# A change to a kernel

A Trainium2 kernel in Tile. Each change is traced through the code before it is run; then its result is given, and at the end why.

## The inputs

From the reference program:

~~~python
D_MODEL = 1024
BATCH = 1
SEQ = 512
DEPTH = 1
PLE_DIM = 256
HEAD_DIM = 64
BRANCH_WIDTH = D_MODEL // 2
N_BRANCHES = 3
NSA_HEADS = BRANCH_WIDTH // HEAD_DIM
NSA_KV_GROUPS = 2
NSA_HPG = NSA_HEADS // NSA_KV_GROUPS
NSA_KV_WIDTH = NSA_KV_GROUPS * HEAD_DIM
NSA_GATE_WIDTH = 3 * NSA_HEADS
CMP_BLOCK = 32
CMP_STRIDE = 16
CMP_HIDDEN = 2 * HEAD_DIM
SEL_BLOCK = 64
SEL_TOPK = 16
WINDOW = 512
Q_BLOCK = 128
SG_GROUPS = 8
SG_CHUNK = 128
RWKV_HEADS = BRANCH_WIDTH // HEAD_DIM
DECAY_LORA = 64
AAA_LORA = 64
RK_SHIFT_WIDTH = 3 * BRANCH_WIDTH + DECAY_LORA + AAA_LORA
IN_SIZES = (BRANCH_WIDTH, 6 * NSA_KV_WIDTH, NSA_GATE_WIDTH, BRANCH_WIDTH,
            BRANCH_WIDTH, BRANCH_WIDTH, BRANCH_WIDTH,
            RK_SHIFT_WIDTH, BRANCH_WIDTH, N_BRANCHES * D_MODEL)
N_IN = 7 * BRANCH_WIDTH + 6 * NSA_KV_WIDTH + NSA_GATE_WIDTH + RK_SHIFT_WIDTH + N_BRANCHES * D_MODEL
NORM_EPS = 1e-6
LN_EPS = 1e-5
GN_EPS = 64e-5
MASK_NEG = -1e30
FORCE_BONUS = 1e4
~~~

The reference program's inputs, by name, type and shape:

~~~text
x: float32 [1, 512, 1024]
p: float32 [1, 1, 512, 256]
norm_g: float32 [1, 1024]
w_in: float32 [1, 1024, 9112]
cmp_w1: float32 [1, 2, 32, 64, 128]
cmp_w2: float32 [1, 2, 128, 64]
cmp_pe: float32 [1, 2, 32, 64]
sg_ln_g: float32 [1, 512]
sg_ln_b: float32 [1, 512]
sg_w: float32 [1, 8, 128, 128]
sg_b: float32 [1, 8, 128]
rk_mu: float32 [1, 1664]
rk_w0: float32 [1, 512]
rk_w2: float32 [1, 64, 512]
rk_a0: float32 [1, 512]
rk_a2: float32 [1, 64, 512]
rk_kk: float32 [1, 8, 64]
rk_ka: float32 [1, 8, 64]
rk_rk: float32 [1, 8, 64]
rk_lnx_g: float32 [1, 512]
rk_lnx_b: float32 [1, 512]
w_branch: float32 [1, 3, 512, 1024]
w_o: float32 [1, 1024, 1024]
ple_norm_g: float32 [1, 1024]
w_ple_gate: float32 [1, 1024, 1024]
w_ple_proj: float32 [1, 256, 1024]
final_norm_g: float32 [1024]
~~~

## The kernel

This version passes the check below. Parts that the changes do not touch are left out, as marked.

~~~python
import math
from contextlib import ExitStack
import concourse.bass as bass
import concourse.tile as tile
from concourse import mybir
from concourse.masks import make_identity
from concourse._compat import with_exitstack
F32 = mybir.dt.float32
R = mybir.dt.float32r
BF = mybir.dt.bfloat16
AF = mybir.ActivationFunctionType
OP = mybir.AluOpType
AX = mybir.AxisListType
PSUM = bass.MemoryType.PSUM
NEG = -1e30
WE, NR, NH, NL = 560, 4, 5, 5
NG = 4
XL = "GV"
XB = 4
XP = 3
KL = "V"
KCA = 3
BS = 3
BO = 1
BP = 2
PS = "VVSG"
ATT = (3, 2, 1, 0)
HOLD = (-1,) * 10 + (1, 2, 3, 4, 5, 6)
CH = {("nz", 3): 7, ("nz", 2): 5}
LV = (("su", 0), ("su", 1), ("sv", 0), ("sv", 1))
LA = 1
C0 = math.exp(-0.5)
O_NQ, O_NKC, O_NVC, O_NKS, O_NVS, O_NKW, O_NVW = 0, 512, 640, 768, 896, 1024, 1152
O_NZ, O_SU, O_SV, O_SZ, O_RS, O_RZ, O_MG = 1304, 1816, 2328, 2840, 3352, 5016, 5528
def f(ap):
    return ap.bitcast(F32)
@with_exitstack
def hybrid_kernel(ctx, tc, x, p, norm_g, w_in, cmp_w1, cmp_w2, cmp_pe, sg_ln_g, sg_ln_b, sg_w, sg_b,
# ... lines 39 to 41 left out
    V, S, G, PE, SY = nc.vector, nc.scalar, nc.gpsimd, nc.tensor, nc.sync
# ... lines 43 to 45 left out
    const = ctx.enter_context(tc.tile_pool(name="const", bufs=1))
    wp = ctx.enter_context(tc.tile_pool(name="wp", bufs=2))
    kp_ctx = ExitStack()
    keep = kp_ctx.enter_context(tc.tile_pool(name="keep", bufs=1))
    pmm = ctx.enter_context(tc.tile_pool(name="pmm", bufs=2, space=PSUM))
    def mm(o, a, b, start, stop, **kw):
        return PE.matmul(o, a, b, start=start, stop=stop, **kw).ins
    ph_ = {"l": V}
    def wload(segs, nk):
        n = sum(s[2] for s in segs)
        m = nk * n
        raw = wp.tile([128, WE], F32, tag="wr", name="wr", bufs=NR)
        h = wp.tile([128, WE], R, tag="wh", name="wh", bufs=NH)
        l = wp.tile([128, WE], R, tag="wl", name="wl", bufs=NL)
# ... lines 60 to 64 left out
        S.copy(h[:, :m], raw[:, :m])
        ph_["l"].tensor_tensor(l[:, :m], raw[:, :m], f(h[:, :m]), OP.subtract)
        return (h[:, :m].rearrange("p (k n) -> p k n", n=n), l[:, :m].rearrange("p (k n) -> p k n", n=n))
    def wparts(segs, nk):
        per = WE // sum(s[2] for s in segs)
        hs, ls = [], []
        for k0 in range(0, nk, per):
            kn = min(per, nk - k0)
            h, l = wload([(w, c0, cn, k0) for w, c0, cn in segs], kn)
            for k in range(kn):
                hs.append(h[:, k, :])
                ls.append(l[:, k, :])
        return hs, ls
    ident = const.tile([128, 128], F32, name="ident")
    make_identity(nc, ident)
    identb = const.tile([128, 128], BF, name="identb")
    V.tensor_copy(identb, ident)
    trib = const.tile([128, 128], BF, name="trib")
    G.memset(trib, 0.0)
    G.affine_select(out=trib, in_=trib, pattern=[[-1, 128]], compare_op=OP.is_ge, fill=NEG, base=0,
                    channel_multiplier=1)
    cmask = const.tile([128, 4, 32], BF, name="cmask")
    G.memset(cmask, 0.0)
    G.affine_select(out=cmask, in_=cmask, pattern=[[128, 4], [-16, 32]], compare_op=OP.is_ge, fill=NEG,
                    base=-31, channel_multiplier=1)
    rowm = const.tile([128, 1], F32, name="rowm")
    G.memset(rowm, 1.0)
    G.affine_select(out=rowm, in_=rowm, pattern=[[0, 1]], compare_op=OP.is_ge, fill=0.0, base=-31,
                    channel_multiplier=1)
    gmask = const.tile([128, 2, 64], BF, name="gmask")
# ... lines 95 to 99 left out
    smask = const.tile([128, 8, 64], BF, name="smask")
    G.memset(smask, 1.0)
    G.memset(smask[:, :, 0:1], 0.0)
    tri = const.tile([128, 128], BF, name="tri")
    G.memset(tri, 1.0)
    G.affine_select(out=tri, in_=tri, pattern=[[1, 128]], compare_op=OP.is_ge, fill=0.0, base=0,
                    channel_multiplier=-1)
    mhalf = const.tile([128, 32], F32, name="mhalf")
    G.memset(mhalf, -0.5)
    bones = const.tile([128, 128], BF, name="bones")
# ... lines 110 to 112 left out
    hind = const.tile([128, 4, 8], F32, name="hind")
# ... lines 114 to 117 left out
    ng8 = const.tile([8, 128], F32, name="ng8")
    ngp = const.tile([128, 8], F32, name="ngp")
    par = const.tile([128, 128], F32, name="par")
    pcol = {}
    def pc(nm, i=0, n=1):
        return par[:, pcol[nm] + i:pcol[nm] + i + n]
    hp_ctx = ExitStack()
    hp = hp_ctx.enter_context(tc.tile_pool(name="hp", bufs=1, side="right"))
    hH = hp.tile([128, 8, 512], R, name="hH")
    hL = hp.tile([128, 8, 512], R, name="hL")
    def fm_block(c0, n, evac, w=None, srcH=None, srcL=None, nk=8, pool=None):
        hs, ls = wparts([(w_in if w is None else w, c0, n)], nk)
        sH, sL = (hH, hL) if srcH is None else (srcH, srcL)
        ps = pmm.tile([128, 512], F32, tag="mm", name="mm_ps")
        for k in range(nk):
            mm(ps[:n], hs[k], sH[:, k, :], k == 0, False)
            mm(ps[:n], hs[k], sL[:, k, :], False, False)
            mm(ps[:n], ls[k], sH[:, k, :], False, k == nk - 1)
        evac(ps)
    def tm_chunk(segs, srcH, srcL, nk, evac):
        n = sum(s[2] for s in segs)
        hs, ls = wparts(segs, nk)
        for t in range(4):
            ts = slice(t * 128, (t + 1) * 128)
            ps = pmm.tile([128, 512], F32, tag="mm", name="mm_ps")
            for k in range(nk):
                mm(ps[:, :n], srcH[:, k, ts], hs[k], k == 0, False)
                mm(ps[:, :n], srcH[:, k, ts], ls[k], False, False)
                mm(ps[:, :n], srcL[:, k, ts], hs[k], False, k == nk - 1)
            evac(t, ps)
    hcp = []
    xp_ctx = ExitStack()
    xp = xp_ctx.enter_context(tc.tile_pool(name="xp", bufs=1))
    xps = xp_ctx.enter_context(tc.tile_pool(name="xps", bufs=XP, space=PSUM))
    xs_ = xp.tile([128, 4, 1024], F32, name="xs_")
    ssx = xp.tile([128, 4], F32, name="ssx")
    rsx = xp.tile([128, 4], F32, name="rsx")
# ... lines 155 to 158 left out
    pw = pw_ctx.enter_context(tc.tile_pool(name="pw", bufs=1, side="right"))
    prow = pw.tile([128, 128], F32, name="prow")
    G.memset(prow, 0.0)
    row = 0
# ... lines 163 to 179 left out
    for nm, w in (("su", 512), ("sv", 512), ("sz", 512), ("rz", 512), ("nz", 512), ("y1", 512), ("sg", 512)):
        dr[nm] = tc.dram_tile([NG * 128 if nm == "sg" else 512, w], F32, name="dr_" + nm)
    ng_ps = xps.tile([128, 8], F32, tag="par", name="ng_ps", bufs=1)
    PE.transpose(ng_ps, ng8, ident[0:8, 0:8])
    V.tensor_copy(ngp, ng_ps)
    for t in range(4):
        ts = slice(t * 128, (t + 1) * 128)
        sqj = xp.tile([128, 1024], F32, tag="sqj", name="sqj", bufs=2)
        S.activation(sqj, xs_[:, t, :], AF.Square, accum_out=ssx[:, t:t + 1])
# ... lines 189 to 191 left out
        for a in range(2):
            ks = slice(4 * a, 4 * a + 4)
            ps = xps.tile([128, 4, 128], F32, tag="xt", name="xt_ps")
            for k in range(4):
                PE.transpose(ps[:, k, :], xs_[:, t, (4 * a + k) * 128:(4 * a + k + 1) * 128], ident)
            tg = xp.tile([128, 4, 128], F32, tag="tg", name="tg", bufs=XB)
            V.tensor_tensor(tg, ps, ngp[:, 4 * a:4 * a + 4].unsqueeze(2).to_broadcast([128, 4, 128]), OP.mult)
            hcp.append(S.copy(hH[:, ks, ts], tg).ins)
            (V if XL[a] == "V" else G).tensor_tensor(hL[:, ks, ts], tg, f(hH[:, ks, ts]), OP.subtract)
    xp_ctx.close()
    AR = keep.tile([128, 2, 4, 512], F32, name="AR")
    kt_, rt = AR[:, 0], AR[:, 1]
    vt = keep.tile([128, 4, 512], F32, name="vt")
    ph_["l"] = V if KL == "V" else G
    st_ctx = ExitStack()
    stp = st_ctx.enter_context(tc.tile_pool(name="stp", bufs=2))
    kcst = const.tile([128, 2, 2, 32], R, name="kcst")
    vcst = const.tile([128, 2, 128], R, name="vcst")
    hm = const.tile([128, 4], F32, name="hm")
    G.memset(hm, 0.0)
    for hh in range(4):
        G.memset(hm[32 * hh:32 * hh + 32, hh:hh + 1], 1.0)
    cp_ctx = ExitStack()
    cpp = cp_ctx.enter_context(tc.tile_pool(name="cpp", bufs=1))
    cps = cp_ctx.enter_context(tc.tile_pool(name="cps", bufs=1, space=PSUM))
    kc2 = cpp.tile([128, 2, 2, 512], F32, name="kc2")
    G.memset(kc2[64:128, :, :, 496:512], 0.0)
    with tc.issue_after(hcp[KCA]):
        wkc = [wparts([(w_in, O_NKC + 128 * kv, 128)], 8) for kv in range(2)]
    for half in range(2):
        c0 = half * 256
        for kv in range(2):
            hs, ls = wkc[kv]
            ps = pmm.tile([128, 512], F32, tag="mm", name="mm_ps")
            for k in range(8):
                mm(ps[:, :256], hs[k], hH[:, k, c0:c0 + 256], k == 0, False)
                mm(ps[:, :256], hs[k], hL[:, k, c0:c0 + 256], False, False)
                mm(ps[:, :256], ls[k], hH[:, k, c0:c0 + 256], False, k == 7)
            sh = 16 if half else 0
            with tc.issue_after(hcp[-1]):
                for g in range(2):
# ... lines 233 to 236 left out
    pp_ps = cps.tile([128, 128], F32, tag="par", name="par_ps")
# ... lines 238 to 240 left out
    hw = const.tile([128, 3, 4], F32, name="hw")
    V.tensor_scalar(hw[:, 0, :], pc("w0", 0, 4), 0.5, None, op0=OP.mult)
    V.tensor_scalar(hw[:, 1, :], pc("a0", 0, 4), 0.5, None, op0=OP.mult)
    V.tensor_scalar(hw[:, 2, :], pc("ka", 0, 4), 0.5, None, op0=OP.mult)
    omu = const.tile([128, 13], F32, name="omu")
    V.tensor_scalar(omu, pc("mu", 0, 13), -1.0, 1.0, op0=OP.mult, op1=OP.add)
    kam = const.tile([128, 4], F32, name="kam")
    V.tensor_scalar(kam, hw[:, 2, :], -1.0, 1.0, op0=OP.mult, op1=OP.add)
    ph_["l"] = G
    w2t = cpp.tile([128, 2, 128], F32, name="w2t")
# ... lines 251 to 254 left out
    for kv in range(2):
        w1t = cpp.tile([128, 16, 128], F32, tag="w1t", name="w1t", bufs=2)
        for lh in range(2):
            SY.dma_start(w1t[lh * 64:lh * 64 + 64], cmp_w1[0, kv, lh * 16:lh * 16 + 16].rearrange("l d h -> d l h"))
        blk = cpp.tile([128, 16, 64], F32, tag="blk", name="blk", bufs=2)
        src = kc2[:, kv].rearrange("p g (n l) -> p l (g n)", l=16)
        V.tensor_tensor(blk, src, pc("pe", kv * 16, 16).unsqueeze(2).to_broadcast([128, 16, 64]), OP.add)
        w1.append(w1t)
        bl.append(blk)
    hid = cps.tile([128, 128], F32, tag="hid", name="hid")
    for l in range(16):
        for kv in range(2):
            mm(hid[kv * 64:kv * 64 + 64], bl[kv][:, l, :], w1[kv][:, l, :], l == 0, l == 15, skip_group_check=True)
    th = cpp.tile([128, 128], F32, tag="th", name="th")
    S.activation(th, hid, AF.Tanh, scale=0.5)
    V.scalar_tensor_tensor(th, th, 1.0, hid, op0=OP.add, op1=OP.mult)
    slp2 = cps.tile([128, 128], F32, tag="slp", name="slp")
    PE.transpose(slp2, th, ident)
    for kv in range(2):
        slp = slp2[:, kv * 64:kv * 64 + 64]
        sl = cpp.tile([128, 2, 4, 32], F32, tag=f"sl{kv}", name="sl")
        if kv == 0:
            sl = sl[:, 0, 0:2, :].rearrange("p g n -> p (g n)")
            V.tensor_copy(sl, slp)
            pk = cps.tile([128, 64], F32, tag="pk", name="pk")
            mm(pk, w2t[:, 0, :], sl, True, True)
            pk2 = pk.rearrange("p (g n) -> p g n", g=2)
            S.activation(kcst[:, :, 0, :], pk2, AF.Copy, scale=0.5)
            V.scalar_tensor_tensor(kcst[:, :, 1, :], pk2, 0.5, f(kcst[:, :, 0, :]), op0=OP.mult, op1=OP.subtract)
        else:
            V.tensor_copy(sl, slp.rearrange("p (g n) -> p g n", g=2).unsqueeze(2).to_broadcast([128, 2, 4, 32]))
            for g in range(2):
                pk = cps.tile([128, 64], F32, tag="pk", name="pk")
                mm(pk, sl[:, g].rearrange("p a n -> p (a n)"), w2t[:, 1, 0:64], True, True)
                S.activation(vcst[:, g, 0:64], pk, AF.Copy, scale=0.5)
                V.scalar_tensor_tensor(vcst[:, g, 64:128], pk, 0.5, f(vcst[:, g, 0:64]),
                                       op0=OP.mult, op1=OP.subtract)
    sh_ctx = ExitStack()
    shp = sh_ctx.enter_context(tc.tile_pool(name="shp", bufs=1, side="right"))
    wla = shp.tile([128, 512], F32, name="wla")
    Sb = [shp.tile([128, 513], F32, name=f"Sb{i}") for i in range(2)]
    for i in range(2):
        G.memset(Sb[i][:, 0:1], 0.0)
    nsb = [0]
    def rs_block(b):
        def ev_s(ps):
            sb = Sb[nsb[0] % 2]
            nsb[0] += 1
            S.activation(sb[:, 1:513], ps, AF.Copy, scale=pc("mu", b))
            o = (rt, kt_, vt)[b // 4][:, b % 4, :] if b < 12 else wla
            V.scalar_tensor_tensor(o, ps, omu[:, b:b + 1], sb[:, 0:512], op0=OP.mult, op1=OP.add)
        fm_block(O_RS + 128 * b, 128, ev_s)
# ... lines 307 to 310 left out
    rp = rk_ctx.enter_context(tc.tile_pool(name="rp", bufs=1))
    Gt = rp.tile([128, 2, 4, 8, 2, 64], F32, name="Gt")
    SV = rp.tile([128, 8, 2, 4, 64], F32, name="SV")
    BKt = rp.tile([128, 8, 4, 2, 64], F32, name="BKt")
    Dt = rp.tile([128, 4, 8], F32, name="Dt")
# ... lines 316 to 318 left out
    pr = pr_ctx.enter_context(tc.tile_pool(name="pr", bufs=1))
    rps = pr_ctx.enter_context(tc.tile_pool(name="rps", bufs=1, space=PSUM))
    w2H = pr.tile([128, 2, 512], R, name="w2H")
    w2L = pr.tile([128, 2, 512], R, name="w2L")
    wlS = pr.tile([128, 2, 512], R, name="wlS")
    wtan = S.activation(wla[0:64], wla[0:64], AF.Tanh).ins
    for i, src in ((0, rk_w2), (1, rk_a2)):
        a, o = (slice(0, 64), slice(64, 128)) if i == 0 else (slice(64, 128), slice(0, 64))
        w2r = pr.tile([128, 520], F32, tag="t", name="w2r", bufs=9)
        SY.dma_start(w2r[0:64, 0:512], src[0])
        SY.dma_start(w2r[64:128, 0:512], src[0])
        with tc.issue_after(wtan):
            S.copy(w2H[:, i, :], w2r[:, 0:512])
        V.tensor_tensor(w2L[:, i, :], w2r[:, 0:512], f(w2H[:, i, :]), OP.subtract)
        S.copy(wlS[a, i, :], wla[a])
        V.tensor_tensor(wlS[o, i, :], wla[a], f(wlS[a, i, :]), OP.subtract)
    ss_ps = rps.tile([128, 4, 8], F32, tag="g", name="ss_ps", bufs=2)
    sqs = []
    for q in range(4):
        sq = pr.tile([128, 520], F32, tag="t", name="sq", bufs=9)
        S.activation(sq[:, 0:512], kt_[:, q, :], AF.Square, scale=pc("kk", q))
        sqs.append(sq)
    for t in range(4):
        for q in range(4):
            for u in range(2):
                mm(ss_ps[u * 64:u * 64 + 64, t, :], sqs[q][:, t * 128 + u * 64:t * 128 + u * 64 + 64], hind[:, q, :],
                   q == 0, q == 3, skip_group_check=True)
    rin = pr.tile([128, 4, 8], F32, name="rin")
    V.tensor_scalar(rin, ss_ps, 1e-24, None, op0=OP.max)
    G.tensor_tensor(rin, rin, mhalf.rearrange("p (a b) -> p a b", b=8), OP.pow)
    hi = pr.tile([128, 4, 128], R, name="hi")
    rT = pr.tile([128, 512], R, name="rT")
    V.memset(f(hi), 0.0)
    V.memset(f(rT), 0.0)
    hi_ps = rps.tile([8, 4, 128], F32, tag="g", name="hi_ps", bufs=2)
# ... lines 354 to 357 left out
    rT_ps = rps.tile([8, 512], F32, tag="g", name="rT_ps", bufs=2)
    for t in range(4):
        PE.transpose(rT_ps[:, t * 128:(t + 1) * 128], rin[:, t, :], ident)
    S.copy(rT[0:8], rT_ps)
    V.tensor_tensor(rT[32:40], rT_ps, f(rT[0:8]), OP.subtract)
    for q in range(4):
        rs_block(q)
        rs_block(8 + q)
        ps = rps.tile([128, 4, 128], F32, tag="y0", name="v_ps")
# ... lines 367 to 371 left out
        def tl(nm, shape=(128, 520)):
            a = pr.tile([128, 520], F32, tag="t", name=nm, bufs=9)
            return a[:, 0:512] if shape[1] == 520 else a.rearrange("p (c t) -> p c t", t=65)
        zw = rps.tile([128, 512], F32, tag="ch", name="zw", bufs=2)
        mm(zw, w2H[:, 0, q * 128:(q + 1) * 128], wlS[:, 0, :], True, False)
        mm(zw, w2L[:, 0, q * 128:(q + 1) * 128], wlS[:, 0, :], False, True)
        sig = tl("sig")
        S.activation(sig, zw, AF.Tanh, scale=0.5, bias=hw[:, 0, q:q + 1])
        V.tensor_scalar(sig, sig, 0.5, 0.5, op0=OP.mult, op1=OP.add)
# ... lines 381 to 387 left out
        S.activation(E2, cum, AF.Exp, scale=C0)
        G.tensor_copy(Dt[:, q, :], E1[:, :, 64])
        za = rps.tile([128, 512], F32, tag="ch", name="za", bufs=2)
        mm(za, w2H[:, 1, q * 128:(q + 1) * 128], wlS[:, 1, :], True, False)
        mm(za, w2L[:, 1, q * 128:(q + 1) * 128], wlS[:, 1, :], False, True)
        ta = tl("ta")
        S.activation(ta, za, AF.Tanh, scale=0.5, bias=hw[:, 1, q:q + 1])
        m1 = tl("m1")
        V.tensor_scalar(m1, ta, hw[:, 2, q:q + 1], kam[:, q:q + 1], op0=OP.mult, op1=OP.add)
        V.tensor_scalar(ta, ta, 0.5, 0.5, op0=OP.mult, op1=OP.add)
        ri = rps.tile([128, 512], F32, tag="ch", name="ri", bufs=2)
        mm(ri, hi[:, q, :], rT, True, True)
        kkn = tl("kkn")
        V.scalar_tensor_tensor(kkn, kt_[:, q, :], pc("kk", q), ri, op0=OP.mult, op1=OP.mult)
        V.tensor_tensor(m1, kt_[:, q, :], m1, OP.mult)
        v3 = lambda a: a.rearrange("p (c t) -> p c t", t=64)
        V.scalar_tensor_tensor(v3(kt_[:, q, :]), v3(kkn), -1.0, E1[:, :, 0:64], op0=OP.mult, op1=OP.mult)
        V.tensor_tensor(kkn, kkn, ta, OP.mult)
        bk = pr.tile([128, 8, 3, 64], F32, tag="bk", name="bk")
# ... lines 407 to 411 left out
        bor = pr.tile([128, 128], F32, tag="bor", name="bor")
        V.tensor_scalar(bor, bones, pc("rk", q), None, op0=OP.mult)
        bo = rps.tile([128, 512], F32, tag="g", name="bo", bufs=2)
        mm(bo, bor, m1, True, True)
        V.tensor_tensor(vt[:, q, :], bo, vt[:, q, :], OP.mult)
        for c0 in (0, 4):
            gps = [rps.tile([128, 4, 2, 64], F32, tag="g", name="g_ps", bufs=2) for e in range(2)]
            for c in range(c0, c0 + 4):
                cs = slice(c * 64, c * 64 + 64)
                for e in range(2):
                    r0 = e * 64
                    st = bk[r0:r0 + 64, c, e:e + 2, :].rearrange("p s t -> p (s t)")
                    mm(gps[e][:, c - c0], st, AR[r0:r0 + 64, :, q, cs], True, True)
            for e in range(2):
                V.tensor_tensor(Gt[:, e, q, c0:c0 + 4], gps[e],
                                gmask.unsqueeze(1).to_broadcast([128, 4, 2, 64]), OP.mult)
        for c0 in (0, 4):
            ps = rps.tile([128, 4, 128], F32, tag="y1", name="bk_ps")
# ... lines 430 to 437 left out
    iv = ch_ctx.enter_context(tc.tile_pool(name="iv", bufs=1))
    rps = ch_ctx.enter_context(tc.tile_pool(name="rps2", bufs=1, space=PSUM))
    XT = iv.tile([128, 32, 64], F32, name="XT")
    G.memset(XT, 0.0)
    iv_ctx = ExitStack()
    iv1 = iv_ctx.enter_context(tc.tile_pool(name="iv1", bufs=1))
    Ml = iv1.tile([128, 32, 32], F32, name="Ml")
    Xl = iv1.tile([128, 32, 32], F32, name="Xl")
    tmp = iv1.tile([128, 1024], F32, name="itmp")
    Dg = tmp.rearrange("p (q c t) -> p q c t", q=4, c=8)
    for Q, cp in enumerate((S.copy, G.tensor_copy, V.tensor_copy, S.copy)):
        rs = slice(32 * Q, 32 * Q + 32)
        cp(Dg[rs], Gt[rs, Q // 2, :, :, 0, 32 * (Q % 2):32 * (Q % 2) + 32])
    X11 = tmp.rearrange("p (a b) -> p a b", b=32)
# ... lines 452 to 466 left out
    iv_ps = [rps.tile([128, 16, 32], F32, tag=f"y{a}", name="iv_ps") for a in range(2)]
# ... lines 468 to 487 left out
    for c in range(8):
        cs = slice(c * 64, c * 64 + 64)
        u = c % 2
        if u == 0:
            Yp = [rps.tile([128, 2, 2, 64], F32, tag=f"y{a}", name="Yp") for a in range(2)]
        r_ps = rps.tile([128, 4, 64], F32, tag="ch", name="r_ps", bufs=2)
# ... lines 494 to 500 left out
        r_sb = iv.tile([128, 4, 64], F32, tag="r_sb", name="r_sb", bufs=2)
        S.copy(r_sb, r_ps)
        u_ps = rps.tile([128, 4, 64], F32, tag="ch", name="u_ps", bufs=2)
        for q in range(4):
            for e in range(2):
                mm(u_ps[own[e], q, :], XT[own[e], q * 8 + c, :], r_sb[own[e], q, :], True, True)
        V.tensor_copy(SV[own[0], c, 0], u_ps[own[0]])
        S.copy(SV[own[1], c, 1], u_ps[own[1]])
        if c < 7:
            s_ps = rps.tile([128, 4, 64], F32, tag="ch", name="st_ps", bufs=2)
            for q in range(4):
                for e in range(2):
                    mm(s_ps[own[e], q, :], BKt[:, c, q, e, :], SV[:, c, e, q, :], True, True)
            tn = iv.tile([128, 4, 64], F32, tag="tn", name="tn", bufs=2)
            dbc = Dt[:, :, c:c + 1].to_broadcast([128, 4, 64])
            if c == 0:
                V.tensor_tensor(tn, s_ps, dbc, OP.mult)
            else:
                V.tensor_tensor(tn, s_ps, sn, OP.add)
                V.tensor_tensor(tn, tn, dbc, OP.mult)
# ... lines 521 to 523 left out
        for e in range(2):
            for q in range(4):
                last = mm(Yp[e][own[q % 2], u, q // 2, :], Gt[:, e, q, c, 1, :], SV[:, c, e, q, :], False,
                          q >= 2, skip_group_check=True)
        canch.append(last)
        if u == 1:
            t = c // 2
            ts = slice(t * 128, (t + 1) * 128)
            mu = iv.tile([128, 2, 2, 2], F32, tag="mu", name="mu", bufs=2)
            yc = iv.tile([128, 2, 2, 2, 64], F32, tag="yc", name="yc", bufs=2)
# ... lines 534 to 536 left out
            for e in range(2):
                V.tensor_tensor(yc[:, :, :, e, :], Yp[e],
                                mu[:, :, :, e].unsqueeze(3).to_broadcast([128, 2, 2, 64]), OP.subtract)
            ycf = yc.rearrange("p a k e i -> p a (k e) i")
            ysq = iv.tile([128, 2, 4, 64], F32, tag="ysq", name="ysq", bufs=1)
            S.activation(ysq, ycf, AF.Square)
            va = iv.tile([128, 2, 4], F32, tag="va", name="va", bufs=2)
            V.tensor_reduce(va, ysq, axis=AX.X, op=OP.add)
            V.tensor_scalar(va, va, 1.0 / 64, 64e-5, op0=OP.mult, op1=OP.add)
            G.tensor_tensor(va, va, mhalf[:, 0:8].rearrange("p (a b) -> p a b", b=4), OP.pow)
            V.tensor_tensor(ycf, ycf, va.unsqueeze(3).to_broadcast([128, 2, 4, 64]), OP.mult)
            ps = rps.tile([128, 2, 2, 2, 64], F32, tag="g", name="yt_ps")
            for a in range(2):
# ... lines 550 to 552 left out
            for q in range(4):
                vq = vt[:, q, ts].rearrange("p (a t) -> p a t", a=2)
                V.scalar_tensor_tensor(vq, ps[:, :, q // 2, q % 2, :], pc("lnx_g", q), vq, op0=OP.mult, op1=OP.add)
    for nm, off in (("su", O_SU), ("sv", O_SV)):
        for hf in range(2):
            ph_["l"] = V if (nm, hf) in LV else G
            def ev_t(t, ps, nm=nm, hf=hf):
                st = stp.tile([128, 512], F32, tag="st", name="st")
                if nm == "sz":
                    S.activation(st[:, 0:256], ps[:, 0:256], AF.Tanh, scale=0.5)
                    V.scalar_tensor_tensor(st[:, 0:256], st[:, 0:256], 1.0, ps[:, 0:256], op0=OP.add, op1=OP.mult)
                else:
                    S.copy(st[:, 0:256], ps[:, 0:256])
                SY.dma_start(dr[nm][t * 128:(t + 1) * 128, hf * 256:hf * 256 + 256], st[:, 0:256])
            tm_chunk([(w_in, off + 256 * hf, 256)], hH, hL, 8, ev_t)
    for m in range(NG):
        ph_["l"] = V if m < 3 else G
        def ev_m(ps, m=m):
            st = stp.tile([128, 512], F32, tag="st", name="st")
            S.activation(st, ps, AF.Tanh, scale=0.5)
            SY.dma_start(dr["sg"][m * 128:(m + 1) * 128, :], st)
# ... lines 574 to 578 left out
    for nm, off in (("sz", O_SZ),):
        for hf in range(2):
            def ev_t(t, ps, nm=nm, hf=hf):
                st = stp.tile([128, 512], F32, tag="st", name="st")
                if nm == "sz":
                    S.activation(st[:, 0:256], ps[:, 0:256], AF.Tanh, scale=0.5)
                    V.scalar_tensor_tensor(st[:, 0:256], st[:, 0:256], 1.0, ps[:, 0:256], op0=OP.add, op1=OP.mult)
                else:
                    S.copy(st[:, 0:256], ps[:, 0:256])
                SY.dma_start(dr[nm][t * 128:(t + 1) * 128, hf * 256:hf * 256 + 256], st[:, 0:256])
# ... lines 589 to 591 left out
    sp = sg_ctx.enter_context(tc.tile_pool(name="sp", bufs=2))
    z0 = sp.tile([128, 512], F32, tag="z", name="z0", bufs=1)
    z3 = sp.tile([128, 512], F32, tag="z3", name="z3", bufs=1)
    lng = sp.tile([128, 512], F32, tag="lng", name="lng", bufs=1)
    lnb = sp.tile([128, 512], F32, tag="lnb", name="lnb", bufs=1)
    SY.dma_start(lng, sg_ln_g.to_broadcast([128, 512]))
    SY.dma_start(lnb, sg_ln_b.to_broadcast([128, 512]))
    us = sp.tile([128, 4, 512], F32, tag="us", name="us", bufs=1)
    wsT = sp.tile([128, 8, 128], F32, tag="wsT", name="wsT", bufs=1)
    for a in range(2):
        wsr = us[:, a].rearrange("p (g t) -> p g t", g=4)
        SY.dma_start(wsr, sg_w[0, 4 * a:4 * a + 4].rearrange("g t s -> t g s"))
        ps = rps.tile([128, 4, 128], F32, tag="s", name="ws_ps")
        for g in range(4):
            PE.transpose(ps[:, g, :], wsr[:, g, :], ident)
        V.tensor_tensor(wsT[:, 4 * a:4 * a + 4, :], ps, tri.unsqueeze(1).to_broadcast([128, 4, 128]), OP.mult)
    vn = sp.tile([128, 4, 512], F32, tag="vn", name="vn", bufs=1)
    mv = sp.tile([128, 4, 2], F32, tag="mv", name="mv", bufs=1)
    for t in range(4):
        rows = slice(t * 128, (t + 1) * 128)
        SY.dma_start(us[:, t, :], dr["su"][rows, :])
        SY.dma_start(vn[:, t, :], dr["sv"][rows, :])
        bs = sp.tile([128, 6], F32, tag="bs", name="bs", bufs=1)
# ... lines 615 to 617 left out
    rs4 = sp.tile([128, 4], F32, tag="rs4", name="rs4", bufs=1)
    V.tensor_scalar(rs4, mv[:, :, 1], 1e-5, None, op0=OP.add)
    G.tensor_tensor(rs4, rs4, mhalf[:, 0:4], OP.pow)
    for t in range(4):
        with tc.issue_after(vanch[LA + 1 + t // 2]):
            V.tensor_scalar(vn[:, t, :], vn[:, t, :], mv[:, t, 0:1], rs4[:, t:t + 1], op0=OP.subtract, op1=OP.mult)
            V.tensor_tensor(vn[:, t, :], vn[:, t, :], lng, OP.mult)
            V.tensor_tensor(vn[:, t, :], vn[:, t, :], lnb, OP.add)
    for g in range(8):
        ps = rps.tile([128, 4, 64], F32, tag="s", name="mx_ps")
        mm(ps, wsT[:, g, :], vn[:, :, g * 64:g * 64 + 64], True, True)
        V.scalar_tensor_tensor(us[:, :, g * 64:g * 64 + 64], ps, pc("sg_b", g), us[:, :, g * 64:g * 64 + 64],
                               op0=OP.add, op1=OP.mult)
    for t in range(4):
        rows = slice(t * 128, (t + 1) * 128)
        zs = (z0, lng, lnb, z3)[t]
        SY.dma_start(zs, dr["sz"][rows, :])
        with tc.issue_after(vanch[6]):
            V.tensor_tensor(us[:, t, :], us[:, t, :], zs, OP.mult)
    for q in range(4):
        ps = rps.tile([128, 512], F32, tag="s", name="ut_ps")
# ... lines 639 to 643 left out
    for nm, off in (("rz", O_RZ), ("nz", O_NZ)):
        for q in range(4):
            def ev_z(ps, nm=nm, q=q):
                st = stp.tile([128, 512], F32, tag="st", name="st")
                S.activation(st, ps, AF.Tanh, scale=0.5)
                V.scalar_tensor_tensor(st, st, 1.0, ps, op0=OP.add, op1=OP.mult)
                SY.dma_start(dr[nm][q * 128:(q + 1) * 128, :], st)
# ... lines 651 to 659 left out
    yp = yp_ctx.enter_context(tc.tile_pool(name="yp", bufs=2, side="right"))
    nsaY = yp.tile([128, 4, 512], F32, name="nsaY", bufs=1)
    def ytiles():
        return (yp.tile([128, 4, 512], R, tag="ysH", name="ysH"), yp.tile([128, 4, 512], R, tag="ysL", name="ysL"))
    def split(h, l, src, sc):
        S.activation(h, src, AF.Copy, scale=sc)
        V.scalar_tensor_tensor(l, src, sc, f(h), op0=OP.mult, op1=OP.subtract)
    nsa_ctx = ExitStack()
    nsa = nsa_ctx.enter_context(tc.tile_pool(name="nsa", bufs=1, side="right"))
    qst = nsa.tile([128, 4, 2, 512], R, name="qst")
    kst = [nsa.tile([128, 2, 2, 512], R, name=f"kst{b}") for b in range(2)]
    vst = nsa.tile([128, 4, 2, 2, 128], R, name="vst")
    nanch = []
    gate = nsa.tile([128, 4, 24], F32, name="gate")
    def ev_v(t, ps):
        pv = ps[:, 0:256].rearrange("p (b g d) -> p b g d", b=2, g=2)
        S.copy(vst[:, t, :, :, 0:64], pv)
        V.tensor_tensor(vst[:, t, :, :, 64:128], pv, f(vst[:, t, :, :, 0:64]), OP.subtract)
        a_ = S.activation(gate[:, t, :], ps[:, 256:280], AF.Tanh, scale=0.5).ins
        nanch.append((a_, V.tensor_scalar(gate[:, t, :], gate[:, t, :], 0.5, 0.5, op0=OP.mult, op1=OP.add).ins))
    tm_chunk([(w_in, O_NVS, 128), (w_in, O_NVW, 152)], hH, hL, 8, ev_v)
    ph_["l"] = V
    for q in range(4):
        def ev_q(ps, q=q):
            S.activation(qst[0:64, q, 0, :], ps[0:64], AF.Copy, scale=0.125)
            a_ = S.activation(qst[64:128, q, 1, :], ps[64:128], AF.Copy, scale=0.125).ins
            V.scalar_tensor_tensor(qst[64:128, q, 0, :], ps[0:64], 0.125, f(qst[0:64, q, 0, :]),
                                   op0=OP.mult, op1=OP.subtract)
            nanch.append((a_, V.scalar_tensor_tensor(qst[0:64, q, 1, :], ps[64:128], 0.125, f(qst[64:128, q, 1, :]),
                                                     op0=OP.mult, op1=OP.subtract).ins))
        fm_block(O_NQ + 128 * q, 128, ev_q)
    for b in range(2):
        def ev_k(ps, b=b):
            K = kst[b]
            for g in range(2):
                a, o = (slice(0, 64), slice(64, 128)) if g == 0 else (slice(64, 128), slice(0, 64))
                S.copy(K[a, g, 0, :], ps[a])
                S.copy(K[o, g, 0, :], ps[a])
                V.tensor_tensor(K[a, g, 1, :], ps[a], f(K[a, g, 0, :]), OP.subtract)
                V.tensor_tensor(K[o, g, 1, :], ps[a], f(K[a, g, 0, :]), OP.subtract)
        fm_block((O_NKS, O_NKW)[b], 128, ev_k)
    zp_ctx = ExitStack()
    zp = zp_ctx.enter_context(tc.tile_pool(name="zp", bufs=4))
    y1H, y1L = ytiles()
    for q in range(4):
        zs = zp.tile([128, 512], F32, tag="z", name="zs")
# ... lines 706 to 709 left out
    for q in range(4):
        zs = zp.tile([128, 512], F32, tag="z", name="zs")
        SY.dma_start(zs, dr["rz"][q * 128:(q + 1) * 128, :])
        with tc.issue_after(nanch[4 + q // 2][0]), tc.issue_after(nanch[4 + q // 2][1]):
            V.scalar_tensor_tensor(vt[:, q, :], vt[:, q, :], pc("lnx_b", q), zs, op0=OP.add, op1=OP.mult)
            split(y2H[:, q, :], y2L[:, q, :], vt[:, q, :], 0.5)
    zp_ctx.close()
    kp_ctx.close()
    ph_["l"] = G
    gp = ctx.enter_context(tc.tile_pool(name="gp", bufs=2))
    macc = gp.tile([128, 8, 512], F32, name="macc", bufs=1)
    def merge(b, yH, yL, first, fin, after=()):
        for m in range(8):
          with ExitStack() as es:
            if m < len(after) and after[m] is not None:
                es.enter_context(tc.issue_after(after[m]))
            sg = gp.tile([128, 512], F32, tag="sg", name="sg")
            if b == 1 and m < NG:
                SY.dma_start(sg, dr["sg"][m * 128:(m + 1) * 128, :])
            else:
                fm_block(O_MG + b * 1024 + m * 128, 128, lambda ps: S.activation(sg, ps, AF.Tanh, scale=0.5))
            def ev_b(ps):
                if first:
                    V.scalar_tensor_tensor(macc[:, m, :], sg, 1.0, ps, op0=OP.add, op1=OP.mult)
                else:
                    V.scalar_tensor_tensor(sg, sg, 1.0, ps, op0=OP.add, op1=OP.mult)
                    (V if b == 0 and m == 7 else G).tensor_tensor(macc[:, m, :], macc[:, m, :], sg, OP.add)
                fin(m)
            fm_block(m * 128, 128, ev_b, w_branch[b], yH, yL, 4)
    at_ctx = ExitStack()
    ap_ = at_ctx.enter_context(tc.tile_pool(name="att", bufs=2, side="right"))
    aps = at_ctx.enter_context(tc.tile_pool(name="aps", bufs=1, space=PSUM))
    anch = []
    for i in ATT:
        isl = slice(i * 128, (i + 1) * 128)
        W = (i + 1) * 128
        sc = aps.tile([128, 8, 64], F32, tag="pt", name="sc_c", bufs=BP)
        for h in range(8):
            mm(sc[:, h, :], qst[:, h // 2, h % 2, isl], kcst[:, h // 4].rearrange("p a n -> p (a n)"), True, True)
        pcm = ap_.tile([128, 8, 32], F32, tag="pcm", name="pcm")
        mx8 = ap_.tile([128, 8], F32, tag="mx8", name="mx8")
        sm8 = ap_.tile([128, 8], F32, tag="sm8", name="sm8")
        V.tensor_tensor(pcm, sc[:, :, 0:32], cmask[:, i:i + 1, :].to_broadcast([128, 8, 32]), OP.add)
        V.tensor_tensor(pcm, sc[:, :, 32:64], pcm, OP.add)
        V.tensor_reduce(mx8, pcm, axis=AX.X, op=OP.max)
        V.tensor_tensor(pcm, pcm, mx8.unsqueeze(2).to_broadcast([128, 8, 32]), OP.subtract)
        S.activation(pcm, pcm, AF.Exp)
        V.tensor_reduce(sm8, pcm, axis=AX.X, op=OP.add)
        V.reciprocal(sm8, sm8)
        gv = gate[:, i, :].rearrange("p (h b) -> p b h", b=3)
        if i == 0:
            V.scalar_tensor_tensor(sm8, sm8, rowm, gv[:, 0, :], op0=OP.mult, op1=OP.mult)
        else:
            V.tensor_tensor(sm8, sm8, gv[:, 0, :], OP.mult)
        V.tensor_tensor(pcm, pcm, sm8.unsqueeze(2).to_broadcast([128, 8, 32]), OP.mult)
        for g in range(2):
            o_ps = aps.tile([128, 512], F32, tag="o", name="o_ps", bufs=BO)
            pc_ps = aps.tile([128, 128], F32, tag="pt", name="pc_ps", bufs=BP)
            PE.transpose(pc_ps, pcm[:, 4 * g:4 * g + 4, :].rearrange("p h n -> p (h n)"), ident)
            pd = ap_.tile([128, 4, 128], F32, tag="pd", name="pd", bufs=1)
            ph = ap_.tile([128, 512], R, tag="ph", name="ph", bufs=3)
            pl = ap_.tile([128, 512], R, tag="pl", name="pl", bufs=3)
            V.tensor_tensor(pd, pc_ps.unsqueeze(1).to_broadcast([128, 4, 128]),
                            hm.unsqueeze(2).to_broadcast([128, 4, 128]), OP.mult)
            pd2 = pd.rearrange("p h t -> p (h t)")
            S.copy(ph, pd2)
            V.tensor_tensor(pl, pd2, f(ph), OP.subtract)
            mm(o_ps, vcst[:, g, :], ph, True, False)
            mm(o_ps[0:64], vcst[:, g, 0:64], pl, False, False)
            for b in range(2):
                P = ap_.tile([128, 4, 512], F32, tag="P", name="P")
                mx = ap_.tile([128, 4], F32, tag="mx", name="mx")
                sm = ap_.tile([128, 4], F32, tag="sm", name="sm")
                for hh in range(4):
                    h = g * 4 + hh
                    s_ps = aps.tile([128, 512], F32, tag="s", name="s_ps", bufs=BS)
                    qs = qst[:, h // 2, h % 2, isl]
                    mm(s_ps[:, :W], qs, kst[b][:, g, 0, :W], True, False)
                    mm(s_ps[:, :W], qs, kst[b][:, g, 1, :W], False, False)
                    mm(s_ps[:, i * 128:W], identb, trib, False, True)
                    V.tensor_reduce(mx[:, hh:hh + 1], s_ps[:, :W], axis=AX.X, op=OP.max, negate=True)
                    S.activation(P[:, hh, :W], s_ps[:, :W], AF.Exp, bias=mx[:, hh:hh + 1],
                                 accum_out=sm[:, hh:hh + 1])
                V.reciprocal(sm, sm)
                V.tensor_tensor(sm, sm, gv[:, 1 + b, g * 4:g * 4 + 4], OP.mult)
                for hh in range(4):
                    if PS[hh] == "S":
                        S.activation(P[:, hh, :W], P[:, hh, :W], AF.Copy, scale=sm[:, hh:hh + 1])
                    else:
                        (G if PS[hh] == "G" else V).tensor_scalar(P[:, hh, :W], P[:, hh, :W], sm[:, hh:hh + 1],
                                                                  None, op0=OP.mult)
                for kt in range(i + 1):
                    p_ps = aps.tile([128, 512], F32, tag="pt", name="p_ps", bufs=BP)
                    for hh in range(4):
                        PE.transpose(p_ps[:, hh * 128:hh * 128 + 128], P[:, hh, kt * 128:kt * 128 + 128], ident)
                    ph = ap_.tile([128, 512], R, tag="ph", name="ph", bufs=3)
                    pl = ap_.tile([128, 512], R, tag="pl", name="pl", bufs=3)
                    S.copy(ph, p_ps)
                    V.tensor_tensor(pl, p_ps, f(ph), OP.subtract)
                    mm(o_ps[0:64], vst[:, kt, b, g, 0:64], pl, False, False)
                    last = mm(o_ps, vst[:, kt, b, g, :], ph, False, b == 1 and kt == i)
            anch.append(last)
            ot = ap_.tile([64, 512], F32, tag="ot", name="ot", bufs=1)
            S.copy(ot, o_ps[64:128])
            o4 = o_ps.rearrange("p (a e t) -> p a e t", a=2, e=2)
            t4 = ot.rearrange("p (a e t) -> p a e t", a=2, e=2)
            for e in range(2):
                V.tensor_tensor(nsaY[e * 64:e * 64 + 64, 2 * g:2 * g + 2, isl], o4[0:64, :, e, :], t4[:, :, e, :],
                                OP.add)
    at_ctx.close()
    nsa_ctx.close()
    hold = [None if h < 0 else anch[h] for h in HOLD]
    merge(1, y1H, y1L, True, lambda m: None, hold[:8])
    merge(2, y2H, y2L, False, lambda m: None, hold[8:])
    y0H, y0L = ytiles()
    for q in range(4):
# ... lines 826 to 829 left out
    mp = ctx.enter_context(tc.tile_pool(name="mp", bufs=1))
    mH = mp.tile([128, 8, 512], R, name="mH")
    mL = mp.tile([128, 8, 512], R, name="mL")
    ep = ctx.enter_context(tc.tile_pool(name="ep", bufs=1))
    x1 = ep.tile([128, 4, 1024], F32, name="x1")
    pp = ep.tile([128, 4, 1024], F32, name="pp")
    fg = ep.tile([128, 1024], F32, name="fg")
    for t in range(4):
        S.dma_start(x1[:, t, :], x[t * 128:(t + 1) * 128, :])
    S.dma_start(fg, final_norm_g.unsqueeze(0).to_broadcast([128, 1024]))
    def fin(m):
        split(mH[:, m, :], mL[:, m, :], macc[:, m, :], 0.5)
    merge(0, y0H, y0L, False, fin)
    yp_ctx.close()
    hp_ctx.close()
    eps = ctx.enter_context(tc.tile_pool(name="eps", bufs=2, space=PSUM))
    e2 = ctx.enter_context(tc.tile_pool(name="e2", bufs=1, side="right"))
    for cc in range(4):
        def ev_o(t, ps, cc=cc):
            V.tensor_tensor(x1[:, t, cc * 256:cc * 256 + 256], ps[:, 0:256], x1[:, t, cc * 256:cc * 256 + 256],
                            OP.add)
        tm_chunk([(w_o, cc * 256, 256)], mH, mL, 8, ev_o)
    hT2 = e2.tile([128, 8, 512], R, name="hT2")
    lT2 = e2.tile([128, 8, 512], R, name="lT2")
    s1 = e2.tile([128, 4], F32, name="s1")
    s2 = e2.tile([128, 4, 4], F32, name="s2")
    s3 = e2.tile([128, 4], F32, name="s3")
    for t in range(4):
        ts = slice(t * 128, (t + 1) * 128)
        sqj = e2.tile([128, 1024], F32, tag="sqj", name="sqj")
        S.activation(sqj, x1[:, t, :], AF.Square, accum_out=s1[:, t:t + 1])
# ... lines 861 to 863 left out
        for a in range(2):
            ps = eps.tile([128, 4, 128], F32, tag="tp", name="x1_ps")
            for k in range(4):
                PE.transpose(ps[:, k, :], x1[:, t, (4 * a + k) * 128:(4 * a + k + 1) * 128], ident)
            tg = e2.tile([128, 4, 128], F32, tag="tg", name="tg", bufs=2)
            V.tensor_tensor(tg, ps, pc("ple_g", 4 * a, 4).unsqueeze(2).to_broadcast([128, 4, 128]), OP.mult)
            S.copy(hT2[:, 4 * a:4 * a + 4, ts], tg)
            V.tensor_tensor(lT2[:, 4 * a:4 * a + 4, ts], tg, f(hT2[:, 4 * a:4 * a + 4, ts]), OP.subtract)
    pt = e2.tile([128, 4, 256], F32, name="pt")
    SY.dma_start(pt, p.rearrange("(t q) d -> q t d", q=128))
    pH = e2.tile([128, 2, 512], R, name="pH")
    pL = e2.tile([128, 2, 512], R, name="pL")
    for k in range(2):
        ps = eps.tile([128, 512], F32, tag="pt", name="pt_ps")
        for t in range(4):
            PE.transpose(ps[:, t * 128:(t + 1) * 128], pt[:, t, k * 128:(k + 1) * 128], ident)
        S.copy(pH[:, k, :], ps)
        V.tensor_tensor(pL[:, k, :], ps, f(pH[:, k, :]), OP.subtract)
    for cc in range(2):
        tm_chunk([(w_pp, cc * 512, 512)], pH, pL, 2,
                 lambda t, ps, cc=cc: S.activation(pp[:, t, cc * 512:cc * 512 + 512], ps, AF.Copy, scale=0.5))
    fins = []
    def out_scale(t, gt, s3t):
        S.activation(x1[:, t, 0:512], x1[:, t, 0:512], AF.Copy, scale=s3t)
        SY.dma_start(out[t * 128:(t + 1) * 128, 0:512], x1[:, t, 0:512])
        V.tensor_scalar(x1[:, t, 512:768], x1[:, t, 512:768], s3t, None, op0=OP.mult)
        V.tensor_scalar(x1[:, t, 768:1024], gt, s3t, None, op0=OP.mult)
        SY.dma_start(out[t * 128:(t + 1) * 128, 512:1024], x1[:, t, 512:1024])
    for cc in range(4):
        cs = slice(cc * 256, cc * 256 + 256)
        def ev_g(t, ps, cc=cc, cs=cs):
            gt = e2.tile([128, 256], F32, tag="gt", name="gt", bufs=3)
# ... lines 896 to 898 left out
            sq = e2.tile([128, 256], F32, tag="sq", name="sq", bufs=2)
# ... lines 900 to 905 left out
            if cc == 3:
# ... lines 907 to 913 left out
                if t == 2:
                    fins.append((t, gt, s3t))
                else:
                    out_scale(t, gt, s3t)
        tm_chunk([(w_pg, cc * 256, 256)], hT2, lT2, 8, ev_g)
_INS = ['x', 'p', 'norm_g', 'w_in', 'cmp_w1', 'cmp_w2', 'cmp_pe', 'sg_ln_g', 'sg_ln_b', 'sg_w', 'sg_b',
        'rk_mu', 'rk_w0', 'rk_w2', 'rk_a0', 'rk_a2', 'rk_kk', 'rk_ka', 'rk_rk', 'rk_lnx_g', 'rk_lnx_b',
        'w_branch', 'w_o', 'ple_norm_g', 'w_ple_gate', 'w_ple_proj', 'final_norm_g']
_OUT_SHAPE = (1, 512, 1024)
def kernel(**inputs):
    import numpy as np
    import concourse.bacc as bacc
    from concourse.bass_utils import run_bass_kernel_spmd
    nc = bacc.Bacc("TRN2", target_bir_lowering=False, num_devices=1)
    arrays, args = {}, []
    for name in _INS:
        a = np.ascontiguousarray(inputs[name])
        arrays[f"in_{name}_dram"] = a
        args.append(nc.dram_tensor(f"in_{name}_dram", a.shape, mybir.dt.from_np(a.dtype),
                                   kind="ExternalInput").ap())
    args.append(nc.dram_tensor("out_0_dram", _OUT_SHAPE, F32, kind="ExternalOutput").ap())
    with tile.TileContext(nc, schedule_with_timeline_sim=True) as tc:
        hybrid_kernel(tc, *args)
    r = run_bass_kernel_spmd(nc, [arrays], core_ids=[0])
    return r.results[0]["out_0_dram"]
~~~

## The check

Each version is built for the chip and then run in the instruction-level simulator with its race detector on. The run must end, and the outputs must be finite and agree with the reference within bounds. A version can fail by a data race, a semaphore race, a deadlock, NaN or inf, wrong values, a read of memory that it has not written, or a refusal by the build. The simulator fills memory that was never written with NaN and refuses most reads of bytes that still belong to an earlier tile. Tile gives a tile its slot at its first write; tiles of one tag take their slots in the order in which the code first writes them, while other ready work may be reordered; a deadlock over slots is found when the kernel is built. The race detector takes semaphore waits and drains, with what follows from them, as order. Queue order serves between TensorE's matmuls and transposes, except in the row-tile case below; on another engine it does not order a compute instruction's write after an earlier compute instruction's read, whatever the distance. It also counts as data races, when nothing orders them, two engines on one PSUM bank and 32-partition quadrant, reads included; two matmuls from different row tiles of one tiling mode into one bank and quadrant; and two Pool instructions in which different Q7 cores both read or both write the same 16 partitions, the cores being counted from each operand's start partition. A wait on an engine's compute instruction covers its earlier compute instructions. Most reads of SBUF or PSUM bytes last written under another tensor's name are refused, padding included.

## Change 1, to the kernel above

~~~diff
--- before.py
+++ after.py
@@ -207,10 +207,6 @@
     stp = st_ctx.enter_context(tc.tile_pool(name="stp", bufs=2))
     kcst = const.tile([128, 2, 2, 32], R, name="kcst")
     vcst = const.tile([128, 2, 128], R, name="vcst")
-    hm = const.tile([128, 4], F32, name="hm")
-    G.memset(hm, 0.0)
-    for hh in range(4):
-        G.memset(hm[32 * hh:32 * hh + 32, hh:hh + 1], 1.0)
     cp_ctx = ExitStack()
     cpp = cp_ctx.enter_context(tc.tile_pool(name="cpp", bufs=1))
     cps = cp_ctx.enter_context(tc.tile_pool(name="cps", bufs=1, space=PSUM))
@@ -740,6 +736,9 @@
     ap_ = at_ctx.enter_context(tc.tile_pool(name="att", bufs=2, side="right"))
     aps = at_ctx.enter_context(tc.tile_pool(name="aps", bufs=1, space=PSUM))
     anch = []
+    pcd = [ap_.tile([128, 4, 128], R, tag=f"pc{k}", name="pcd", bufs=1) for k in range(3)]
+    for k in range(3):
+        G.memset(f(pcd[k]), 0.0)
     for i in ATT:
         isl = slice(i * 128, (i + 1) * 128)
         W = (i + 1) * 128
@@ -766,16 +765,11 @@
             o_ps = aps.tile([128, 512], F32, tag="o", name="o_ps", bufs=BO)
             pc_ps = aps.tile([128, 128], F32, tag="pt", name="pc_ps", bufs=BP)
             PE.transpose(pc_ps, pcm[:, 4 * g:4 * g + 4, :].rearrange("p h n -> p (h n)"), ident)
-            pd = ap_.tile([128, 4, 128], F32, tag="pd", name="pd", bufs=1)
-            ph = ap_.tile([128, 512], R, tag="ph", name="ph", bufs=3)
-            pl = ap_.tile([128, 512], R, tag="pl", name="pl", bufs=3)
-            V.tensor_tensor(pd, pc_ps.unsqueeze(1).to_broadcast([128, 4, 128]),
-                            hm.unsqueeze(2).to_broadcast([128, 4, 128]), OP.mult)
-            pd2 = pd.rearrange("p h t -> p (h t)")
-            S.copy(ph, pd2)
-            V.tensor_tensor(pl, pd2, f(ph), OP.subtract)
-            mm(o_ps, vcst[:, g, :], ph, True, False)
-            mm(o_ps[0:64], vcst[:, g, 0:64], pl, False, False)
+            pch, pcl = pcd[g], pcd[2]
+            for hh in range(4):
+                r = slice(32 * hh, 32 * hh + 32)
+                S.copy(pch[r, hh, :], pc_ps[r])
+                V.tensor_tensor(pcl[r, hh, :], pc_ps[r], f(pch[r, hh, :]), OP.subtract)
             for b in range(2):
                 P = ap_.tile([128, 4, 512], F32, tag="P", name="P")
                 mx = ap_.tile([128, 4], F32, tag="mx", name="mx")
@@ -806,8 +800,14 @@
                     pl = ap_.tile([128, 512], R, tag="pl", name="pl", bufs=3)
                     S.copy(ph, p_ps)
                     V.tensor_tensor(pl, p_ps, f(ph), OP.subtract)
-                    mm(o_ps[0:64], vst[:, kt, b, g, 0:64], pl, False, False)
-                    last = mm(o_ps, vst[:, kt, b, g, :], ph, False, b == 1 and kt == i)
+                    if b == 0 and kt == 0:
+                        mm(o_ps, vst[:, kt, b, g, :], ph, True, False)
+                        mm(o_ps[0:64], vst[:, kt, b, g, 0:64], pl, False, False)
+                        mm(o_ps, vcst[:, g, :], pch.rearrange("p h t -> p (h t)"), False, False)
+                        mm(o_ps[0:64], vcst[:, g, 0:64], pcl.rearrange("p h t -> p (h t)"), False, False)
+                    else:
+                        mm(o_ps[0:64], vst[:, kt, b, g, 0:64], pl, False, False)
+                        last = mm(o_ps, vst[:, kt, b, g, :], ph, False, b == 1 and kt == i)
             anch.append(last)
             ot = ap_.tile([64, 512], F32, tag="ot", name="ot", bufs=1)
             S.copy(ot, o_ps[64:128])
~~~

### Trace

1. The hunks, in order.
- Hunk 1 removes `hm` ([128, 4] F32, pool `const`) and its five Pool memsets.
- Hunk 2 adds three tiles `pcd[0..2]`, [128, 4, 128] R, tags `pc0`, `pc1`, `pc2`, bufs=1, pool `att`, each zeroed by `G.memset(f(pcd[k]), 0.0)`.
- Hunk 3 removes `pd`, one `ph`/`pl` pair and two matmuls into `o_ps`. It adds, per head, `S.copy(pch[r, hh, :], pc_ps[r])` and a subtract into `pcl[r, hh, :]`, with `pch = pcd[g]`, `pcl = pcd[2]`.
- Hunk 4 moves `start=True` on `o_ps` (tag `o`, BO = 1) to trip b = 0, kt = 0 and places the two `vcst` matmuls after it.

2. Hunk 1. The only printed reader of `hm` was the multiply into `pd`, removed in hunk 3. The Pool neighbour that follows, `G.memset(kc2[64:128, :, :, 496:512], 0.0)`, writes another tile. Parts of `ev_g`, `kernel` and `wload` are left out, and the finding rests on the printed lines.

3. Hunk 2, names and first writes. The three tiles share `name="pcd"` under three tags. Is a shared name refused? The printed `gps = [rps.tile(..., name="g_ps", bufs=2) for e in range(2)]` holds two live tiles under one name, and the tags here give each tile its own slot. Each memset covers 128 partitions × 512 elements × 4 B = 2048 B per partition, the whole tile. `f` is a bitcast of the same tile, as in `V.memset(f(hi), 0.0)`, where `hi` later feeds a matmul as R. The target is SBUF, legal for Pool. Do the three memsets race among the Q7 cores? They all start at partition 0, so the same Q7 core writes the same 16 partitions in each, and they write three different tiles, so no byte is shared either. The matmuls read all 512 columns on 128 partitions, every one written by the memset first.

4. Space, as a difference per partition. Removed: `pd` 4 × 128 × 4 = 2048 B from `att`, and `hm` from `const`. Tags `ph` and `pl` keep their 3 slots each, because the kt loop still allocates them. Added: 3 × 2048 = 6144 B. Net growth in `att` is 4096 B. The total cannot be formed: sizes such as `y2H`'s allocation and the closing of several pools sit in omitted lines. During attention the printed live pools include `wp` (14 × 2240 = 31360 B), `hp` (32768), `nsa` (about 41400), `gp` (20480), `yp` (40960) and `att` (about 39000 after the change), roughly 206000 B before `const`. Against the 229376 B of an active partition that leaves room; against about 213000 B usable after the descriptor scratch it is tight, with `const` adding about 5000 B. This point remains open as a possible refusal, not a shown one.

5. Hunk 3, values. `pc_ps` is the transpose of `pcm[:, 4g:4g+4, :]`, so partition 32·hh + n holds head hh, block n, and the 128 columns are queries. The old `pd[p, h, t]` was `pc_ps[p, t]` where p lies in quadrant h, else 0. The new loop: hh = 0 writes `pch[0:32, 0, :]`; hh = 2 writes `pch[64:96, 2, :]`; hh = 3 writes `pch[96:128, 3, :]`. Off-diagonal blocks are never written again and keep the zero of the memset. The diagonal blocks are fully rewritten on each use, so nothing from an earlier i or g survives. High part and residual match the old `ph` and `pl` element for element.

6. Hunk 3, operands and order. Starts are 0, 32, 64, 96 with 32 partitions each, the form of `cp(Dg[rs], ...)` with `rs = slice(32 * Q, 32 * Q + 32)` on both ScalarE and VectorE. The subtract has one PSUM input, `pc_ps[r]`, and one SBUF input; the Trainium skill, "PSUM — Partial Sum Buffer", allows VectorE at most one tensor input from PSUM. With one SBUF input the two-quadrant hang cannot arise. Do ScalarE and VectorE collide on the bank of `pc_ps`? On quadrant hh the subtract reads `pch[r, hh, :]`, which the copy writes, so it waits for that copy. The copy for hh + 1 touches a different quadrant, and Tile serializes same-bank pairs of two engines within a tile besides. No conflict is left.

7. Reuse of `pcl` and `pch`. Group g = 0 writes `pcd[2]`, the matmul at b = 0, kt = 0 reads it, then g = 1 rewrites it. That write after read crosses from TensorE to VectorE on one tile, traced in that program order, and Tile places the wait. `pcd[0]` is rewritten at the next i under the same kind of edge. Can a cycle form? The g = 1 subtract waits on a g = 0 matmul, which needs nothing of g = 1: it rests on the g = 0 `pc_ps`, `pch`, `pcl`, `ph`, `pl` and `p_ps`, and on the `o` slot. Tag `pt` with BP = 2 for i = 3: `sc`, `pc_ps` (g = 0), eight `p_ps`, `pc_ps` (g = 1). The g = 1 `pc_ps` gets its slot after all g = 0 `p_ps` tiles are first written, so it cannot hold a slot that they need; the other slot frees through ScalarE and VectorE readers that do not depend on g = 1. The `o` slot frees after `S.copy(ot, ...)` and the `nsaY` adds of the previous group. The graph has no loop.

8. Hunk 4, accumulation. First trip: `mm(o_ps, vst[:, 0, 0, g, :], ph, True, False)` writes 128 partitions × 512 columns, the whole bank. By the Trainium skill, "PSUM — Partial Sum Buffer", it clears the written-bits on all four quadrants, overwrites, and sets them. The following three matmuls add: `pl` on rows 0:64, `vcst` × `pch` on 0:128, `vcst[:, g, 0:64]` × `pcl` on 0:64. Shapes: stationary [128, 128] or [128, 64], moving [128, 512], all R, contraction 128, so a single row tile. For i = 3: b = 0 runs kt = 0 (new branch), 1, 2, 3; b = 1 runs kt = 0..3 in the else branch, stop at kt = 3. For i = 0: b = 0, kt = 0 takes the new branch; b = 1, kt = 0 takes the else branch with stop true. The six kinds of term are those of before, in another order of addition.

9. `last`. The new branch does not assign it. Is a stale instruction appended? b = 1 always passes through the else branch at least once, so `anch.append(last)` receives this group's closing matmul, and `anch` still has 8 entries for `HOLD` indices 1 to 6.

10. Weighing. No certain fault was found in values, written-bits, slots or ordering. The open point is the 4096 B of growth in a well-filled SBUF, which would appear as a refusal at build. The riskiest new access is the matmul reading all of `pcl` while only its diagonal is refreshed; `G.memset(f(pcd[k]), 0.0)` closes the unwritten part, and Tile's tracking of `pcd[2]` orders the rewrite. The forecast is a pass.

Verdict before the run: it passes the check (chance of passing: 77 in 100).

### Result

The version passed the check.

## Why change 1 passed

A near version failed with a data race:

~~~text
PsumBankConflict: PSUM bank conflict (core 0): PE WRITE(o_ps_4129) and the earlier PE WRITE(o_ps_4129) both use PSUM bank 4, partitions 0-31, and nothing orders them: the earlier instruction is PE instruction #2335 and engine PE is only synchronized with PE instructions through #2322. PSUM collision: two Tensor Engine matmuls from different row tiles (stationary operands at SBUF partitions 0 and 32, tiling mode 32x128) write the same PSUM bank quadrant (partitions 0-63 and 0-127) without ordering. The PE array runs different row tiles of one tiling mode concurrently; on trn2 this is NRT error 1004 (PSUM_COLLISION) at 4 or more fp32 columns per matmul and silently wrong sums at 1-2 columns.
[cut]
~~~

From that version to this one:

~~~diff
--- before.py
+++ after.py
@@ -737,4 +737,7 @@
     aps = at_ctx.enter_context(tc.tile_pool(name="aps", bufs=1, space=PSUM))
     anch = []
+    pcd = [ap_.tile([128, 4, 128], R, tag=f"pc{k}", name="pcd", bufs=1) for k in range(3)]
+    for k in range(3):
+        G.memset(f(pcd[k]), 0.0)
     for i in ATT:
         isl = slice(i * 128, (i + 1) * 128)
@@ -763,13 +766,9 @@
             pc_ps = aps.tile([128, 128], F32, tag="pt", name="pc_ps", bufs=BP)
             PE.transpose(pc_ps, pcm[:, 4 * g:4 * g + 4, :].rearrange("p h n -> p (h n)"), ident)
-            pch = ap_.tile([128, 128], R, tag="pch", name="pch")
-            pcl = ap_.tile([128, 128], R, tag="pcl", name="pcl")
-            S.copy(pch, pc_ps)
-            V.tensor_tensor(pcl, pc_ps, f(pch), OP.subtract)
-            def cmp_values():
-                for hh in range(4):
-                    r, o = slice(32 * hh, 32 * hh + 32), slice(128 * hh, 128 * hh + 128)
-                    mm(o_ps[:, o], vcst[r, g, :], pch[r], False, False, skip_group_check=True)
-                    mm(o_ps[0:64, o], vcst[r, g, 0:64], pcl[r], False, False, skip_group_check=True)
+            pch, pcl = pcd[g], pcd[2]
+            for hh in range(4):
+                r = slice(32 * hh, 32 * hh + 32)
+                S.copy(pch[r, hh, :], pc_ps[r])
+                V.tensor_tensor(pcl[r, hh, :], pc_ps[r], f(pch[r, hh, :]), OP.subtract)
             for b in range(2):
                 P = ap_.tile([128, 4, 512], F32, tag="P", name="P")
@@ -805,5 +804,6 @@
                         mm(o_ps, vst[:, kt, b, g, :], ph, True, False)
                         mm(o_ps[0:64], vst[:, kt, b, g, 0:64], pl, False, False)
-                        cmp_values()
+                        mm(o_ps, vcst[:, g, :], pch.rearrange("p h t -> p (h t)"), False, False)
+                        mm(o_ps[0:64], vcst[:, g, 0:64], pcl.rearrange("p h t -> p (h t)"), False, False)
                     else:
                         mm(o_ps[0:64], vst[:, kt, b, g, 0:64], pl, False, False)
~~~

The weakest place is `o_ps`, one PSUM bank that takes every value matmul of a group (the score matmuls go to `sc` and `s_ps`). The Trainium skill, "PSUM — Partial Sum Buffer", states that different row tiles may not write one bank at once and that software must order them; the message agrees. The check lets TensorE queue order serve except across row tiles of one tiling mode in one bank and quadrant.

The near version's `cmp_values` contracted 32 partitions at a time, with `vcst[r, g, :]` starting at 0, 32, 64 and 96. Its columns `o` were disjoint, but the bank was shared. The message names `o_ps`, stationary partitions 0 and 32, and outputs 0-63 and 0-127. The pair is likely `mm(o_ps[0:64, o], vcst[r, g, 0:64], pcl[r], ...)` at hh = 0 and `mm(o_ps[:, o], vcst[r, g, :], pch[r], ...)` at hh = 1.

The passing version issues `mm(o_ps, vcst[:, g, :], pch.rearrange("p h t -> p (h t)"), False, False)` and its `pcl` twin over all 128 partitions. That is one row tile, so queue order holds, as it did for the `vcst[:, g, :]` matmuls of the kernel before the change. Heads stay separate through `G.memset(f(pcd[k]), 0.0)`: only blocks `[r, hh, :]` are rewritten, so the other quadrants add zero. Behaviour on the chip: not run.

The trace in hindsight. Step 8 decided it with "contraction 128, so a single row tile", backed by the zeroed off-diagonal blocks of steps 3 and 5. One false figure is in step 4: "`const` adding about 5000 B". The printed `const` tiles without `hm` add to 6040 B unpadded, which brings the printed total to about 212100 B against about 212,800 B. Step 2 also names `kernel` among the parts left out; that function is printed whole, and the omissions are in `hybrid_kernel`. Step 4 rested on left-out lines (pool closings, the allocation of `y2H`), and step 6 took the legality of the partition starts from the passing `cp(Dg[rs], ...)` lines. The pass settles the space doubt and shows that the shared `name="pcd"` and the `pt` slots build without refusal or deadlock.

To carry over. When a change alters matmuls that accumulate into one PSUM tile, check the start partition and partition count of each stationary operand: 32-partition slices at different starts are different row tiles, and where two of them share one tiling mode and one bank and quadrant, queue order does not separate them even on disjoint columns. A zero-filled block-diagonal operand contracted over 128 partitions stays in one row tile, provided a memset covers the blocks never rewritten.
